# A change to a kernel

A Trainium2 kernel in raw Bass. Each change is traced through the code before it is run; then its result is given, and at the end why.

## The inputs

From the reference program:

~~~python
D_MODEL = 1024
BATCH = 1
SEQ = 512
DEPTH = 2
HEAD_DIM = 64
D_MIX = D_MODEL
N_HEADS_FOX = D_MIX // (2 * HEAD_DIM)
N_HEADS_DIL = D_MIX // (2 * HEAD_DIM)
D_FOX = N_HEADS_FOX * HEAD_DIM
D_DIL = N_HEADS_DIL * HEAD_DIM
N_IN = 4 * D_FOX + N_HEADS_FOX + 4 * D_DIL
PLE_DIM = 256
ROPE_THETA = 500000.0
ROPE_DIM = HEAD_DIM // 4
DILATED_PATTERNS = ((128, 1), (512, 4), (2048, 16))
BLOCK = 128
EPS = 1e-6
NEG = -1e30
FORGET_BIAS_INIT = 3.0
CHUNK = 64
N_MEM = 256
D_MIX_2 = D_MODEL
D_A = D_MIX_2 // 2
D_B = D_MIX_2 - D_A
HGRN_KDIM = 128
HGRN_HEADS = D_A // HGRN_KDIM
HGRN_VDIM = D_A // HGRN_HEADS
POOL_WINDOWS = (2, 4, 8, 16)
POOL_GROUPS = len(POOL_WINDOWS)
POOL_CH = D_B // POOL_GROUPS
D_IN = 4 * D_A + D_B
D_FF = ((8 * D_MODEL // 3) + 127) // 128 * 128
XA_HEADS = 4
XA_HEAD_DIM = D_MODEL // XA_HEADS
_drawn_inputs = setup_inputs
def setup_inputs(seed=0):
    out = dict(first_inputs(seed))
    for name, value in second_inputs(seed + 1).items():
        if name != "x":
            out[name + "_2"] = value
    return out
def setup_inputs(seed=0):
    import zlib
    import numpy as np
    out = dict(_drawn_inputs(seed))
    spreads = {}
    factors = {'b_f': 40.952,
     'qk_norm_g': 3.672,
     'ple_norm_g': 3.472,
     'xa_norm_2': 5.451,
     'mem_norm_2': 3.752}
    for name, (base, spread) in spreads.items():
        noise = np.random.default_rng([zlib.crc32(name.encode()), seed]).standard_normal(out[name].shape)
        drawn = base * np.exp(spread * noise) if base else spread * noise
        out[name] = __import__('jax').numpy.asarray(drawn.astype(out[name].dtype))
    for name, factor in factors.items():
        out[name] = (out[name] * factor).astype(out[name].dtype)
    return out
~~~

## The kernel

This version passes the check below. Parts that the changes do not touch are left out, as marked.

~~~python
from contextlib import ExitStack
import numpy as np
import concourse.bass as bass
from concourse import mybir
F32 = mybir.dt.float32
F32R = mybir.dt.float32r
I32 = mybir.dt.int32
U8 = mybir.dt.uint8
ALU = mybir.AluOpType
ACT = mybir.ActivationFunctionType
AX = mybir.AxisListType
P = 128
DEPTH = 2
SEQ = 512
NT = SEQ // P
D = 1024
# ... lines 17 to 27 left out
MT = NMEM // P
DFF = 2816
DA = 512
HH = 4
LEVELS = 7
# ... lines 33 to 38 left out
NCHUNK = DFF // 256
# ... lines 40 to 44 left out
HALFP = P // 2
def constants():
# ... lines 47 to 57 left out
    ident = np.eye(P, dtype=np.float32)
# ... lines 59 to 64 left out
    for n in range(LEVELS):
        m = P >> (n + 1)
        ref = (t // (2 * m)) * 2 * m + m - 1
        right = (t // m) % 2 == 1
# ... lines 69 to 72 left out
    after = (s > t).astype(np.float32)
    half = P // 2
# ... lines 75 to 88 left out
class Signal:
    def __init__(self, sem, base):
        self.sem, self.base = sem, base
    def at(self, n):
        return self.sem, self.base + n
class Signals:
    def __init__(self, nc, ctx):
        self.nc, self.ctx, self.sems, self.counts = nc, ctx, {}, {}
# ... lines 97 to 102 left out
class Memory:
    def __init__(self, nc):
        self.nc, self.top = nc, (nc.sbuf_base + 63) // 64 * 64
    def put(self, name, shape, dtype=F32):
        size = 4
        for n in shape[1:]:
            size *= n
        if dtype == U8:
            size //= 4
        h = self.nc.alloc_sbuf_tensor_at(name, shape, dtype, offset=self.top)
        self.top += (size + 63) // 64 * 64
        assert self.top <= self.nc.sbuf_usable_end, (name, self.top, self.nc.sbuf_usable_end)
        return h
# ... lines 116 to 134 left out
class Weights:
    def __init__(self, sig, raw, hi, lo, dram):
        self.raw, self.hi, self.lo, self.dram = raw, hi, lo, dram
        self.loaded = [sig(f"w_loaded{i}", 0) for i in range(2)]
        self.hi_done, self.lo_done, self.used = sig("w_hi_done", 0), sig("w_lo_done", 0), sig("w_used", 0)
        self.next, self.hi_next, self.lo_next = 0, 0, 0
        self.paired = {}
# ... lines 142 to 181 left out
        at = ("a12", "a11", "a22", "s1", "s3", "s2", "s4").index(name)
# ... lines 183 to 223 left out
    def split_lo(self, dve, g):
# ... lines 225 to 229 left out
        dve.tensor_tensor(self.lo[g % 2][:], self.raw[g % 2][:], self.hi[g % 2][:], ALU.subtract).then_inc(self.lo_done.sem, 1)
    def lo_quarter(self, dve, g, j):
        part = slice(j * 512, (j + 1) * 512)
        if j == 0:
            assert g == self.lo_next, g
            self.lo_next += 1
            dve.wait_ge(*self.hi_done.at(g + 1))
        i = dve.tensor_tensor(self.lo[g % 2][:, part], self.raw[g % 2][:, part], self.hi[g % 2][:, part], ALU.subtract)
        if j == 3:
            i.then_inc(self.lo_done.sem, 1)
    def ready(self, pe, g):
        pe.wait_ge(*self.lo_done.at(g + 1))
    def wait_used(self, eng, g):
        eng.wait_ge(*self.used.at(g + 1))
    def part(self, g, a, n):
        return self.hi[g % 2][:, a:a + n], self.lo[g % 2][:, a:a + n]
def split_products(pe, out, still, moving, first, last, onto=False):
# ... lines 247 to 250 left out
def tokens_block(pe, w, g, u, half, outs, nt=NT, ready=None, before=None):
    w.ready(pe, g)
    order = [(j, t) for j in range(4) for t in range(nt)] if ready else [(j, t) for t in range(nt) for j in range(4)]
    for j, t in order:
# ... lines 255 to 259 left out
        last = split_products(pe, outs(t), [x[:, k, t * P:(t + 1) * P] for x in u], w.part(g, j * 512, 512), k == 0, k == KD - 1)
    last.then_inc(w.used.sem, 1)
def features_block(pe, w, g, u, outs, ready=None, chunk_done=None, hooks={}):
    w.ready(pe, g)
    for f, k in [(f, k) for k in range(KD) for f in range(2)] if ready else [(f, k) for f in range(2) for k in range(KD)]:
        if ready and f == 0:
            ready(pe, k)
        last = split_products(pe, outs(f), w.part(g, k * 256 + f * P, P), [x[:, k, :] for x in u], k == 0, k == KD - 1)
        if chunk_done and f == 0 and k == KD - 1:
            last.then_inc(chunk_done.sem, 1)
        if (f, k) in hooks:
            hooks[f, k](pe)
    last.then_inc(w.used.sem, 1)
class Feed:
    def __init__(self, sig, k, u=None, gain=None, opening=False):
        self.k, self.u, self.gain = k, u, gain
        self.x = sig("x_done", 0 if opening else KD)
        self.hi, self.lo = (sig(n, KD if u else 0) for n in ("u_hi", "u_lo"))
        self.squared, self.summed = sig("x_squared", KD), sig("x_summed", KD - 1)
# ... lines 279 to 291 left out
    def split_lo(self, dve, c):
        dve.wait_ge(*self.hi.at(c + 1))
        dve.scalar_tensor_tensor(self.u[1][:, c, :], self.k.XT[:, c, :], self.gain(c), self.u[0][:, c, :],
                                 ALU.mult, ALU.subtract).then_inc(self.lo.sem, 1)
# ... lines 296 to 304 left out
class RowNorm:
    def __init__(self, sig, k, feed, bank=7, along=True, row_bank=None, negative=False):
        self.k, self.feed, self.bank, self.negative = k, feed, bank, negative
        self.row_bank = bank if row_bank is None else row_bank
        self.summed, self.mean_ready, self.root_ready, self.ready = (
            sig(f"rows_{n}", 1) for n in ("summed", "mean", "root", "ready"))
        self.turned, self.row_ready = (sig(f"rows_{n}", 1 if along else 0) for n in ("turned", "row"))
# ... lines 312 to 343 left out
class Opening(Stage):
    def __init__(self, sig, k, m, feed, ins):
        self.k, self.m, self.feed, self.ins = k, m, feed, ins
        self.x_arrived = [sig(f"x_arrived{c}", 16) for c in range(KD)]
        self.tables, self.small = sig("tables_arrived", 32), sig("small_arrived", 16 * 6)
        self.fa_hi, self.fa_lo = sig("fa_hi", 1), sig("fa_lo", 1)
        self.ident_arrived, self.gains_arrived = sig("ident_arrived", 16), sig("gains_arrived", 16)
        k.w.first_pieces(sig)
    def sync(self, sp):
# ... lines 353 to 362 left out
        sp.dma_start(k.ident[:], ins["ident"]).then_inc(self.ident_arrived.sem, 16)
# ... lines 364 to 388 left out
    def vector(self, dve):
# ... lines 390 to 400 left out
        dve.tensor_tensor(m.fa_both[:, :, NH:2 * NH], m.fa_raw[:], m.fa_both[:, :, 0:NH], ALU.subtract).then_inc(self.fa_lo.sem, 1)
class Angles(Stage):
    def __init__(self, sig, m, opening):
        self.m, self.tables, self.angles = m, opening.tables, sig("angles_ready", 2)
# ... lines 405 to 434 left out
class Residual(Stage):
    def __init__(self, sig, k, g0, u, feed, ready, aside=None, banks=(4, 5, 6, 7)):
        self.k, self.g0, self.u, self.feed, self.u_ready, self.aside, self.banks = k, g0, u, feed, ready, aside, banks
        self.first_done, self.turn, self.begun = sig("res_first", 3), None, 0
# ... lines 439 to 497 left out
            features_block(pe, self.k.w, self.g0 + b, self.u, lambda f: self.bank(2 * b + f),
                           ready=self.u_ready if b == 0 else None, chunk_done=self.first_done if b else None)
# ... lines 500 to 507 stand in the diff
    def hi_of(self, act, c):
        act.wait_ge(*self.turned.at(self.place(c)))
        act.activation(self.u[0][:, c, :], self.k.PS[:, self.BANKS[c], :], ACT.Copy).then_inc(self.hi.sem, 1)
    def lo_of(self, dve, c):
        dve.wait_ge(*self.hi.at(self.place(c)))
        dve.tensor_tensor(self.u[1][:, c, :], self.k.PS[:, self.BANKS[c], :], self.u[0][:, c, :], ALU.subtract).then_inc(self.lo.sem, 1)
    def tile(self, pe, c):
        earlier = [x for x in self.ORDER[:self.place(c) - 1] if self.BANKS[x] == self.BANKS[c]]
        if earlier:
# ... lines 517 to 524 stand in the diff
            self.tile(pe, c)
        out.tile(pe, 0, 7)
        pe.wait_ge(*self.rec.outread.at(HH))
        out.tile(pe, 1, 4)
        out.tile(pe, 0, 0)
        out.tile(pe, 0, 1)
        self.tile(pe, 3)
        out.tile(pe, 0, 2)
        out.tile(pe, 1, 5)
        out.tile(pe, 0, 3)
        for c in (6, 7, 0, 1, 2, 3):
            out.tile(pe, 1, c)
class TwoParts:
    def __init__(self, first, rest):
        self.first, self.rest = first, rest
    def __getitem__(self, at):
        return (self.first if at[1] < NT else self.rest)[at]
class HeadScores:
    def __init__(self, sig, k, m, mask):
        self.PS, self.m, self.mask = k.PS, m, mask
        self.scored, self.shifted, self.exped, self.turned = (
            sig(f"att_{n}", t) for n, t in (("scored", NH), ("shifted", NH), ("exped", NH * NT), ("turned", NH)))
        self.tops = sig("att_tops", NH)
        self.at = [k.PS[:, 1, 384:512], k.PS[:, 2, 0:256], k.PS[:, 1, 0:384], k.PS[:, 0, 0:512]]
    def products(self, pe, h):
# ... lines 550 to 554 left out
        i.then_inc(self.scored.sem, 1)
    def add_mask(self, dve, h):
        m = self.m
        dve.wait_ge(*self.scored.at(h + 1))
# ... lines 559 to 586 left out
class PairScores:
    def __init__(self, sig, k, m, mask):
        self.PS, self.m, self.mask = k.PS, m, mask
        self.scored, self.shifted, self.exped, self.turned = (
            sig(f"att_{n}", t) for n, t in (("scored", NH), ("shifted", NH), ("exped", NH * NT), ("turned", NH)))
        self.tops = sig("att_tops", NH // 2)
    def at(self, odd, t):
        bank, a = ((2, 384), (0, 0), (2, 0), (0, 0))[t]
        return self.PS[:, bank + odd, a:a + (t + 1) * P]
# ... lines 596 to 605 left out
    def next_products(self, pe, pair):
        self.product(pe, pair, 2)
        self.product(pe, pair, 0).then_inc(self.scored.sem, 1)
    def last_products(self, pe, pair):
        pe.wait_ge(*self.tops.at(pair + 1))
        self.product(pe, pair, 1).then_inc(self.scored.sem, 1)
# ... lines 612 to 616 left out
    def mask_tops(self, dve, pair):
        dve.wait_ge(*self.scored.at(2 * pair + 1))
# ... lines 619 to 625 left out
    def mask_last(self, dve, h):
        dve.wait_ge(*self.scored.at(2 * (h // 2) + 2))
# ... lines 628 to 656 left out
class HeadsProjection(Stage):
    def __init__(self, sig, k, m, g0, u, layer, dilated, scores, opening, rows=None, u_ready=None, mixed=None, rows_free=None):
        self.k, self.m, self.g0, self.u, self.layer, self.dilated = k, m, g0, u, layer, dilated
        self.scores, self.opening, self.rows, self.u_ready, self.mixed, self.rows_free = scores, opening, rows, u_ready, mixed, rows_free
# ... lines 661 to 695 left out
    def scalar(self, act):
        k, m, w, g0 = self.k, self.m, self.k.w, self.g0
# ... lines 698 to 704 left out
        def squares(j):
            act.wait_ge(*self.z_out.at(NT * (j + 1)))
            if self.mixed and j == 0:
                act.wait_ge(*self.mixed[0].at(self.mixed[1]))
# ... lines 709 to 712 left out
        def even_heads(j):
            act.wait_ge(*self.turned.at(j + 1))
            dst, src = self.heads(j, 0)
            act.activation(dst, src, ACT.Copy, scale=self.SCALES[j]).then_inc(self.even_copied.sem, 1)
# ... lines 717 to 768 left out
    def vector(self, dve):
        k, m, w, g0 = self.k, self.m, self.k.w, self.g0
# ... lines 771 to 802 left out
        def odd_heads(j):
            dve.wait_ge(*self.turned.at(j + 1))
            dst, src = self.heads(j, 1)
# ... lines 806 to 853 left out
        k, m, w, g0, u = self.k, self.m, self.k.w, self.g0, self.u
# ... lines 855 to 861 left out
        def project(part, half, bank, before=None):
# ... lines 863 to 934 left out
    def gate_piece(self, pe, n):
        f, half = n // 2, n % 2
# ... lines 937 to 943 left out
class Attention(Stage):
    def __init__(self, sig, k, m, scores, proj, dest, first):
        self.k, self.m, self.scores, self.proj, self.dest, self.first, self.follower = k, m, scores, proj, dest, first, None
        self.pt_act, self.pt_dve = sig("att_ptact", NH), sig("att_ptdve", NH)
        self.out_done, self.mixed = sig("att_out", PAIRS), sig("att_mixed", PAIRS)
        self.inverse, self.spread, self.weighed = sig("att_inverse", PAIRS), sig("att_spread", PAIRS), sig("att_weighed", PAIRS)
        self.widened = sig("att_widened", PAIRS)
        self.hi, self.lo = sig("mix_hi", PAIRS), sig("mix_lo", PAIRS)
# ... lines 952 to 984 left out
    def weigh(self, dve, pair):
        dve.wait_ge(*self.spread.at(pair + 1))
        dve.wait_ge(*self.proj.g_out.at(pair + 1))
        g = self.m.G[:, pair, :]
        dve.tensor_tensor(g, self.k.PS[:, self.SPREAD, :], g, ALU.mult).then_inc(self.weighed.sem, 1)
# ... lines 990 to 1060 left out
        proj = self.proj
# ... lines 1062 to 1140 left out
        scores, proj, follower = self.scores, self.proj, self.follower
# ... lines 1142 to 1172 left out
class PerLayer(Stage):
    def __init__(self, sig, k, m, g, layer, pT, p_free):
        self.k, self.m, self.g, self.layer, self.pT, self.p_free = k, m, g, layer, pT, p_free
        self.arrived, self.hi, self.lo = sig("p_arrived", 16), sig("p_hi", 1), sig("p_lo", 1)
        self.pair_done, self.copied = sig("ple_pair", 3), sig("ple_copied", 4)
# ... lines 1178 to 1212 left out
class Gate(Stage):
    def __init__(self, sig, k, m, g0, u, feed, u_ready, rows):
        self.k, self.m, self.g0, self.u, self.feed, self.u_ready, self.rows = k, m, g0, u, feed, u_ready, rows
        self.first_done, self.scaled, self.sig_done = sig("res_first", 4), sig("gate_scaled", KD), sig("gate_sig", KD)
# ... lines 1217 to 1267 left out
class FeedForward(Stage):
    def __init__(self, sig, k, m, g0, u, u_ready, rows, feed, incoming, T, aside=None):
        self.k, self.m, self.g0, self.u, self.u_ready, self.rows, self.feed, self.aside = k, m, g0, u, u_ready, rows, feed, aside
        self.incoming, self.T = incoming, T
        self.scaled, self.silu, self.weighed, self.gated, self.h_hi, self.h_lo = (
            sig(f"ff_{n}", NCHUNK) for n in ("scaled", "silu", "weighed", "gated", "h_hi", "h_lo"))
        self.last_first = sig("ff_last_first", 0 if feed.u else 1)
        self.pair_done, self.added = sig("ff_pair", 3 * NCHUNK), sig("ff_added", 4 * (NCHUNK - 1))
        self.end, self.floors = g0 + 3 * NCHUNK, None
        n = 2 * (NCHUNK - PLAIN)
        self.products, self.reads, self.first_copied = sig("heads_z_out_ff_products", 6 * n), sig("heads_v_out_ff_reads", 6 * n), sig("heads_g_out_ff_first_copied", n)
        self.gained, self.t_pool, self.t_dve = sig("heads_g_scaled_ff_gained", KD), sig("heads_normed_ff_t_pool", 2), sig("heads_turned_ff_t_dve", 2)
        self.t_hi, self.t_lo = sig("heads_even_copied_ff_t_hi", 4), sig("heads_odd_copied_ff_t_lo", 4)
        for c in range(PLAIN, NCHUNK):
            k.w.pair(sig, self.up(c))
            k.w.pair(sig, self.gate(c))
# ... lines 1284 to 1387 left out
    def vector(self, dve):
# ... lines 1389 to 1394 left out
        def first_sums(n, to):
# ... lines 1396 to 1403 left out
            dve.tensor_tensor(to[:, 1, 256:512], to[:, 1, 256:512], bank[3], ALU.subtract).then_inc(self.reads.sem, 1)
# ... lines 1405 to 1408 left out
        def last_sums(n, g, to):
# ... lines 1410 to 1415 left out
            dve.tensor_tensor(to[:, 0, 256:512], bank[3], to[:, 0, 256:512], ALU.subtract).then_inc(self.reads.sem, 1)
            dve.drain()
        def t_wide():
# ... lines 1419 to 1422 left out
            dve.tensor_tensor(T.wide[:, 3], self.gained_part(self.B21), T.wide[:, 2], ALU.subtract).then_inc(self.t_dve.sem, 1)
# ... lines 1424 to 1426 left out
        def gate_plain(c):
            w.wait_used(dve, self.gate(c))
            dve.wait_ge(*self.weighed.at(c + 1))
            dve.tensor_tensor(m.h[:], k.PS[:, 2:4, :], m.a[:], ALU.mult).then_inc(self.gated.sem, 1)
        def weigh(c):
            dve.wait_ge(*self.silu.at(c + 1))
            dve.tensor_tensor(m.a[:], m.a[:], R, ALU.mult).then_inc(self.weighed.sem, 1)
        def low(c):
            dve.wait_ge(*self.h_hi.at(c + 1))
            dve.tensor_tensor(m.h_lo[c % 2][:], m.h[:], m.h_hi[c % 2][:], ALU.subtract).then_inc(self.h_lo.sem, 1)
# ... lines 1437 to 1508 left out
        last = NCHUNK - 1
# ... lines 1510 to 1523 left out
        else:
# ... lines 1525 to 1529 left out
            for c in (KD - 2, KD - 1):
                if c == KD - 2:
                    dve.wait_ge(*self.last_first.at(1))
                else:
                    w.wait_used(dve, self.down(last))
# ... lines 1535 to 1600 left out
class SecondTables:
    def __init__(self, sig, m, ins):
        self.m, self.ins = m, ins
        self.arrived, self.masks_arrived = sig("tables2_arrived", 16), sig("masks_arrived", 16)
# ... lines 1605 to 1611 left out
class Floors:
    def __init__(self, proj):
        self.proj = proj
# ... lines 1615 to 1667 left out
class MixerProjection(Stage):
    def __init__(self, sig, k, m, g0, u, layer, u_ready, rows, ins, tables):
        self.k, self.m, self.g0, self.u, self.layer, self.u_ready, self.rows, self.ins, self.tables = (
            k, m, g0, u, layer, u_ready, rows, ins, tables)
        self.small, self.logits = sig("mixer_small", 16 * 4), sig("memory_arrived", 16)
        self.rmax, self.rexp, self.rsum = sig("mixer_rmax", 1), sig("mixer_rexp", 1), sig("mixer_rsum", 1)
        self.rln, self.zread, self.zmin = sig("mixer_rln", 1), sig("mixer_zread", 2 * NT), sig("mixer_zmin", NT)
# ... lines 1675 to 1681 stand in the diff
        sp.wait_ge(*self.k.w.used.at(self.g0 - 2))
        sp.dma_start(m.hnorm[:], ins["hgrn_norm"][l]).then_inc(self.small.sem, 16)
# ... lines 1684 to 1688 left out
    def scalar(self, act):
        k, m, w, g0 = self.k, self.m, self.k.w, self.g0
# ... lines 1691 to 1717 left out
        act.activation(m.t2[:], m.t2[:], ACT.Ln, bias=1.0).then_inc(self.ln2.sem, 1)
        w.split_hi(act, g0 + 6)
# ... lines 1720 to 1725 stand in the diff
        w.split_hi(act, g0 + 9)
        w.wait_used(act, g0 + 7)
        each(m.G, 4, ACT.Silu, k.rt).then_inc(self.silu.sem, 1)
        for g in range(4):
            act.wait_ge(*self.pooled.at(g + 1))
            act.activation(m.pT[:, g, :], k.PS[:, g, :], ACT.Copy).then_inc(self.pool_copied.sem, 1)
        w.split_hi(act, g0 + 10)
    def vector(self, dve):
        k, m, w, g0 = self.k, self.m, self.k.w, self.g0
# ... lines 1735 to 1758 left out
        dve.tensor_tensor(m.t2[:], m.t2[:], rows[1], ALU.subtract).then_inc(self.diff.sem, 1)
# ... lines 1760 to 1763 left out
        dve.tensor_tensor(m.LF[:], m.LF[:], m.t2[:], ALU.add).then_inc(self.lf.sem, 1)
        w.split_lo(dve, g0 + 6)
        w.split_lo(dve, g0 + 7)
# ... lines 1767 to 1772 stand in the diff
        w.split_lo(dve, g0 + 10)
    def tensor(self, pe):
        k, m, w, g0 = self.k, self.m, self.k.w, self.g0
        def project(part, half, bank, ready=None, before=None):
            tokens_block(pe, w, g0 + 2 * part + half, self.u, half, lambda t: k.PS[:, bank + t, :], ready=ready, before=before)
        project(0, 0, 0, ready=self.u_ready)
        project(0, 1, 0, before=lambda pe, t: self.rows.sums(pe) if t == 1 else None)
        self.rows.turn(pe)
        project(1, 0, 4, before=lambda pe, t: pe.wait_ge(*self.rows.row_ready.at(1)) if t == 3 else None)
# ... lines 1782 to 1791 left out
        for g in range(4):
            for t in range(NT):
                out = k.PS[:, g, t * P:(t + 1) * P]
                i = pe.matmul(out, m.U[:, t, g * P:(g + 1) * P], m.band(g, 1 if t else 0), start=True, stop=t == 0)
                if t:
                    i = pe.matmul(out, m.U[:, t - 1, g * P:(g + 1) * P], m.band(g, 2), start=False, stop=True)
            i.then_inc(self.pooled.sem, 1)
        pe.wait_ge(*self.silu.at(1))
        for half in range(2):
            features_block(pe, w, g0 + 8 + half, self.u, lambda f: k.PS[:, 4 + 2 * half + f, :])
# ... lines 1802 to 1808 stand in the diff
    def scalar(self, act):
# ... lines 1810 to 1834 stand in the diff
            dve.wait_ge(*self.suffix_exp.at(c + 1))
            dve.tensor_tensor(m.Kp[:, c, :], m.Kp[:, c, :], m.K[:, c, :], ALU.mult).then_inc(self.kp.sem, 1)
        dve.wait_ge(*self.proj.qread.at(HH))
# ... lines 1838 to 1844 stand in the diff
        dve.wait_ge(*self.dec_exp.at(1))
        dve.tensor_copy(m.St[:, 0, :], k.PS[:, 5, :]).then_inc(self.state_read.sem, 1)
        for c in (1, 2):
            dve.drain()
            for h in range(HH):
                cols = slice(h * P, (h + 1) * P)
# ... lines 1851 to 1853 left out
            i.then_inc(self.state_read.sem, 1)
    def tensor(self, pe):
        k, m, uh = self.k, self.m, self.u[0]
        for g in range(4):
            pe.wait_ge(*self.proj.pool_copied.at(g + 1))
            for t in range(NT):
                i = pe.matmul(k.PS[:, g, t * P:(t + 1) * P], m.pT[:, g, t * P:(t + 1) * P], m.pool_w[:, g * P:(g + 1) * P],
# ... lines 1861 to 1868 stand in the diff
            pe.matmul(k.PS[:, 4 + c, :], uh[:, 6, P:2 * P], late, start=False, stop=True).then_inc(self.suffix.sem, 1)
    def decays(self, pe):
        k, m = self.k, self.m
        for c in (1, 2):
            for h in range(HH):
                d = (c - 1) * HH + h
                i = pe.matmul(k.PS[:, 4, d:d + 1], m.LF[:, c, h * P:(h + 1) * P], k.ones[:], start=True, stop=True)
        i.then_inc(self.dec.sem, 1)
    def take_decays(self, act):
        act.wait_ge(*self.dec.at(1))
        act.activation(self.m.dec[:], self.k.PS[:, 4, 0:HH * 2], ACT.Exp).then_inc(self.dec_exp.sem, 1)
    def states(self, pe):
# ... lines 1881 to 1883 left out
        for c in range(NT - 1):
            for h in range(HH):
                cols = slice(h * P, (h + 1) * P)
                i = pe.matmul(k.PS[:, 5 + c, cols], m.Kp[:, c, cols], m.V[:, c, cols], start=True, stop=True)
        i.then_inc(self.outer.sem, 1)
class Recurrence(Stage):
    UNITS = 5
# ... lines 1891 to 1899 stand in the diff
    def right(ap, n, side=1):
        mm = P >> (n + 1)
        return ap.rearrange("p (b two m) -> p b two m", two=2, m=mm)[:, :, side, :]
    def gpsimd(self, pool):
        m, right = self.m, self.right
# ... lines 1905 to 1907 left out
        for h in range(HH):
            pool.wait_ge(*self.kcopied.at(h + 1))
            pool.wait_ge(*self.exped.at(NT * (h + 1)))
# ... lines 1911 to 1916 stand in the diff
            act.wait_ge(*self.kturned.at(h + 1))
            act.activation(m.Kf[h % 2][:], k.PS[:, 4, :], ACT.Copy).then_inc(self.kcopied.sem, 1)
        def exps(h, tiles):
            for c in tiles:
                act.wait_ge(*self.summed.at(NT * h + c + 1))
                b = 2 * (c % 2)
                act.activation(m.E[(h + 1) % 2][:, :, c * P:(c + 1) * P].rearrange("p l (a t) -> p a l t", a=2),
                               k.PS[:, b:b + 2, :].rearrange("p a (l t) -> p a l t", t=HALFP), ACT.Exp).then_inc(self.exped.sem, 1)
# ... lines 1925 to 1964 left out
    def norm(self, dve, n, heads):
# ... lines 1966 to 1969 left out
        for h in heads:
            part = m.mix[:, :, h * P:(h + 1) * P]
            rs = m.orstd[:, h * NT:(h + 1) * NT].unsqueeze(2).to_broadcast([P, NT, P])
            dve.tensor_tensor(part, part, rs, ALU.mult).then_inc(self.mixed.sem, 1)
    def vector(self, dve):
        k, m, right = self.k, self.m, self.right
        def weigh(h, levels):
            dve.wait_ge(*self.exped.at(NT * (h + 1)))
            E = m.E[(h + 1) % 2]
            for n in levels:
                e = right(E[:, n, :], n)
# ... lines 1981 to 1988 stand in the diff
            AT = m.AT[h % 2]
            for unit in range(self.UNITS):
                dve.wait_ge(*self.scored.at(self.UNITS * h + unit + 1))
                b = 5 + unit % 2
                for n in (2 * unit, 2 * unit + 1):
                    if n < LEVELS:
                        mm = P >> (n + 1)
                        a = (n % 2) * 256
                        dve.copy_predicated(right(AT[:].rearrange("p c t -> p (c t)"), n),
# ... lines 1998 to 2000 left out
                if unit == self.UNITS - 1:
                    dve.copy_predicated(AT[:].rearrange("p c t -> p (c t)"), m.masks[:, LEVELS * 256:], k.PS[:, b, :])
# ... lines 2003 to 2016 stand in the diff
        def finish(h):
            dve.wait_ge(*self.outsq.at(h + 1))
            dve.tensor_reduce(m.osum[:, h * NT:(h + 1) * NT], m.mix[:, :, h * P:(h + 1) * P], AX.X, ALU.add)
            dve.drain()
            dve.tensor_tensor(m.mix[:, :, h * P:(h + 1) * P], k.PS[:, 7, :].rearrange("p (c v) -> p c v", v=P),
                              m.G[:, :, h * P:(h + 1) * P], ALU.mult)
            dve.drain()
            dve.sem_inc(self.outread.sem, 1)
        dve.wait_ge(*self.zeroed.at(2))
        weigh(0, range(LEVELS))
# ... lines 2027 to 2036 stand in the diff
            keep(h)
        self.turn.lo_of(dve, 7)
        self.norm(dve, 0, (0, 1, 2))
        finish(HH - 1)
        self.invert(dve, 1)
        for c in (0, 1, 2):
            self.turn.lo_of(dve, c)
        self.norm(dve, 1, (3,))
        self.turn.lo_of(dve, 3)
    def tensor(self, pe):
        k, m, right, uh = self.k, self.m, self.right, self.u[0]
        def turn_keys(h):
# ... lines 2049 to 2056 left out
            i.then_inc(self.kturned.sem, 1)
        def sums(h, c):
# ... lines 2059 to 2062 left out
            pe.matmul(second, late, uh[:, 5, :], start=True, stop=False)
            pe.matmul(second[:, LEVELS * HALFP:], early, uh[:, 6, 2 * P:2 * P + HALFP], start=False, stop=True)
            pe.matmul(first, early, uh[:, 4, :], start=True, stop=True).then_inc(self.summed.sem, 1)
# ... lines 2066 to 2075 stand in the diff
                if unit < self.UNITS - 1:
                    for n in (2 * unit, 2 * unit + 1):
                        if n < LEVELS:
# ... lines 2079 to 2085 stand in the diff
                                      m.Q[:, h, c * P:(c + 1) * P], start=True, stop=True)
                i.then_inc(self.scored.sem, 1)
                if unit < 2 and 1 <= h < HH - 1:
                    sums(h + 1, 2 + unit)
                if unit == 3 and h < HH - 2:
# ... lines 2091 to 2095 left out
                if unit in (1, 3) and h == 3:
                    self.turn.out.tile(pe, 0, 4 if unit == 1 else 5)
                if unit == 2 and h == 3:
# ... lines 2099 to 2104 stand in the diff
                pe.wait_ge(*self.states.state_read.at(NT - 1))
            cols = slice(h * P, (h + 1) * P)
            for c in range(NT):
# ... lines 2108 to 2114 left out
        pe.wait_ge(*self.states.tables_hi.at(2))
# ... lines 2116 to 2123 left out
        for h in range(HH):
# ... lines 2125 to 2128 left out
            if h == 2:
                pe.wait_ge(*self.exped.at(NT * HH))
# ... lines 2131 to 2134 left out
class CrossProjection(Stage):
    def __init__(self, sig, k, m, g0, u, u_ready, rows, first, gain, mem_in):
        self.k, self.m, self.g0, self.u, self.u_ready, self.rows, self.first, self.gain, self.mem_in = (
            k, m, g0, u, u_ready, rows, first, gain, mem_in)
        self.mem_arrived, self.mem_hi, self.mem_lo = sig("memory_arrived", 16), sig("memory_hi", KD), sig("memory_lo", KD)
        once = 1 if first else 0
        self.mem_squared, self.mem_reduced, self.mem_summed = sig("memory_squared", once), sig("memory_reduced", once), sig("memory_summed", once)
        self.mem_mean, self.mem_root, self.mem_ready = sig("memory_mean", once), sig("memory_root", once), sig("memory_ready", once)
        self.mem_turned, self.mem_row = sig("memory_turned", once), sig("memory_row", once)
        self.q_copied, self.k_copied, self.v_copied = (sig(f"cross_{n}copied", 4) for n in "qkv")
        self.q_lo, self.k_hi, self.k_lo, self.v_lo = (
            sig(n, 4) for n in ("mixer_pooled", "mixer_pool_copied", "states_mapped", "states_mapped_read"))
# ... lines 2147 to 2153 left out
        k, m, w, g0 = self.k, self.m, self.k.w, self.g0
# ... lines 2155 to 2197 left out
    def vector(self, dve):
        k, m, w, g0 = self.k, self.m, self.k.w, self.g0
        def query_lo(b):
# ... lines 2201 to 2204 left out
            dve.scalar_tensor_tensor(m.q_lo[b // 2][:, 2 * (b % 2):2 * (b % 2) + 2, :], k.PS[:, j:j + 2, :], XD ** -0.5,
                                     m.q_hi[:, 2 * b:2 * b + 2, :], ALU.mult, ALU.subtract).then_inc(self.q_lo.sem, 1)
        def key_lo(b):
            dve.wait_ge(*self.k_hi.at(b + 1))
            dve.tensor_tensor(m.k_lo[:, 2 * b:2 * b + 2, :], m.kT[:, 2 * b:2 * b + 2, :], m.k_hi[:, 2 * b:2 * b + 2, :],
                              ALU.subtract).then_inc(self.k_lo.sem, 1)
        def value_lo(n):
            for t in range(MT):
                dve.wait_ge(*self.v_copied.at(MT * n + t + 1))
                part = slice(n * 512, (n + 1) * 512)
                dve.scalar_tensor_tensor(m.V_lo[:, t, part], k.PS[:, 4 + 2 * n + t, :], k.mem_rt[:, t:t + 1], m.V_hi[:, t, part],
                                         ALU.mult, ALU.subtract).then_inc(self.v_lo.sem, 1)
# ... lines 2217 to 2226 left out
        for c in range(KD):
            dve.wait_ge(*self.mem_hi.at(c + 1))
            dve.scalar_tensor_tensor(m.mem_lo[:, c, :], m.mem_raw[:, c, :], self.gain(c), m.mem_hi[:, c, :],
                                     ALU.mult, ALU.subtract).then_inc(self.mem_lo.sem, 1)
# ... lines 2231 to 2243 left out
        for b in range(4):
# ... lines 2245 to 2247 left out
            dve.tensor_tensor(m.kT[:, 2 * b:2 * b + 2, :], k.PS[:, j:j + 2, 0:NMEM],
                              k.mem_R[:].unsqueeze(1).to_broadcast([P, 2, NMEM]), ALU.mult).then_inc(self.k_copied.sem, 1)
# ... lines 2250 to 2261 left out
    def tensor(self, pe):
        k, m, w, g0 = self.k, self.m, self.k.w, self.g0
# ... lines 2264 to 2287 left out
        for n in range(2):
            for half in range(2):
                tokens_block(pe, w, g0 + 8 + 2 * n + half, um, half, lambda t: k.PS[:, 4 + 2 * n + t, :], nt=MT)
                if n == 0:
                    pe.wait_ge(*self.k_copied.at(3 + half))
                    pe.wait_ge(*self.k_lo.at(half + 1))
                    self.attend.scores(pe, half)
class CrossAttention(Stage):
    BANKS = (4, 4, 0, 2)
    def __init__(self, sig, k, m, u, proj):
        self.k, self.m, self.u, self.proj = k, m, u, proj
        proj.attend = self
        self.scored, self.max, self.exped = sig("att_scored", XH), sig("att_shifted", XH), sig("att_exped", NT * XH)
        self.p, self.turned, self.ptact = sig("cross_p", XH), sig("att_turned", XH), sig("att_ptact", MT * XH)
        self.ptdve, self.out, self.hi = sig("att_ptdve", MT * XH), sig("att_out", 2 * XH), sig("mix_hi", 2 * XH)
        self.lo = sig("mix_lo", 2 * XH)
# ... lines 2304 to 2310 left out
    def scalar(self, act):
        k, m = self.k, self.m
        for h in range(XH):
            act.wait_ge(*self.turned.at(h + 1))
            for j in range(MT):
                act.activation(m.P_hi[h % 2][:, j, :], k.PS[:, self.BANKS[h] + j, :], ACT.Copy).then_inc(self.ptact.sem, 1)
# ... lines 2317 to 2323 left out
    def maxes(self, dve, h):
        k, m = self.k, self.m
        dve.wait_ge(*self.scored.at(h + 1))
# ... lines 2327 to 2353 left out
    def scores(self, pe, h):
# ... lines 2355 to 2363 left out
        i.then_inc(self.scored.sem, 1)
# ... lines 2365 to 2395 left out
class Closing(Stage):
    def __init__(self, sig, k, rows, feed, out):
        self.k, self.rows, self.feed, self.out = k, rows, feed, out
        self.done, self.stored = sig("final_done", KD), sig("final_stored", 16 * KD)
# ... lines 2400 to 2447 left out
    mem.top = rows_at
    m.wide = [mem.put(f"wide{i}", [P, SEQ]) for i in range(2)]
    mem.top = big
    m.MT = [mem.put(f"mixT_{n}", [P, PAIRS, SEQ], F32R) for n in ("hi", "lo")]
    at = mem.top
    k.UB = (mem.put("uh_b", [P, KD, SEQ], F32R), mem.put("ul_b", [P, KD, SEQ], F32R))
    end = mem.top
    mem.top = at
    m.QT, m.KT = mem.put("QT", [HEAD + 2, NH, SEQ]), mem.put("KT", [HEAD + 2, NH, SEQ])
    assert mem.top <= end
    mem.top = at
# ... lines 2459 to 2462 left out
    mem.top = end
    m.V, m.G = mem.put("V1", [P, NT, NH * HEAD]), mem.put("G1", [P, NT, NH * HEAD])
    end = mem.top
    mem.top = end - 4 * NT * NH * HEAD * 2
    m.ple = mem.put("ple", [P, KD, SEQ])
    assert mem.top == end
    m.S = [mem.put(f"S{i}", [P, 1280]) for i in range(2)]
# ... lines 2470 to 2473 left out
    mem.top = end
# ... lines 2475 to 2478 left out
    mem.top = end
    m.p_raw = mem.put("p_raw", [P, 2, SEQ])
    m.p_hi, m.p_lo = mem.put("p_hi", [P, 2, SEQ], F32R), mem.put("p_lo", [P, 2, SEQ], F32R)
    m.sig = [mem.put(f"sig{i}", [P, SEQ]) for i in range(2)]
    assert mem.top <= big + 88 * 1024
    return m
def second_memory(mem, k, big, ua, rows_at):
# ... lines 2486 to 2488 left out
    m.level, m.after = m.table[:, 0:(LEVELS + 1) * P], m.table[:, (LEVELS + 1) * P:]
# ... lines 2490 to 2497 left out
    mem.top = at = big
    m.mix = mem.put("mix2", [P, NT, D])
    mem.top = at
    m.LFhi = mem.put("LF_hi", [P, NT, D], F32R)
    mem.top = at
# ... lines 2503 to 2505 left out
    mem.top = big + 72 * 1024
# ... lines 2507 to 2509 left out
    mem.top = rows_at
    k.w_S = mem.put("w_S", [P, 1536])
    mem.top = at
    m.q_hi = mem.put("q_hi", [P, KD, SEQ], F32R)
    mem.top = ub
    m.t1, m.t2, m.U = (mem.put(n, [P, NT, DA]) for n in ("t1", "t2", "U2"))
    m.one_less, m.pscale, m.hnorm = (mem.put(n, [P, DA]) for n in ("one_less", "pscale", "hnorm"))
    mem.top = ub
    m.pT, m.Kp = mem.put("pT", [P, 4, SEQ]), mem.put("Kp", [P, NT, DA])
    mem.top = ub
    m.E = [mem.put(f"E{i}", [P, LEVELS + 1, SEQ]) for i in range(2)]
    mem.top = ub + 32 * 1024
    shared = mem.top
    m.LF, m.K, m.V, m.G = (mem.put(n, [P, NT, DA]) for n in ("LF", "K2", "V2", "G2"))
# ... lines 2524 to 2526 left out
    mem.top = late
# ... lines 2528 to 2531 left out
    mem.top = shared
# ... lines 2533 to 2537 left out
    def combined(name, at):
        T = Box()
        mem.top = at
        T.hi = mem.put(f"{name}_hi", [P, 4, 4, 256], F32R)
        T.wide = mem.put(f"{name}_wide", [P, 4, 4, 256])
        mem.top = at + 16 * 1024
# ... lines 2544 to 2546 left out
    mem.top = shared
# ... lines 2548 to 2552 left out
    mem.top = ua + 24 * 1024
    m.q_lo.append(mem.put("q_lo1", [P, 4, SEQ], F32R))
    mem.top = ub
    m.kT = mem.put("kT", [P, KD, NMEM])
    m.k_lo, m.V_lo = mem.put("k_lo", [P, KD, NMEM], F32R), mem.put("V_lo", [P, MT, D], F32R)
    m.P_lo = [mem.put(f"P_lo{i}", [P, MT, SEQ], F32R) for i in range(2)]
    mem.top = ua
    m.mem_hi, m.mem_lo = mem.put("mem_hi", [P, KD, NMEM], F32R), mem.put("mem_lo", [P, KD, NMEM], F32R)
# ... lines 2561 to 2566 stand in the diff
    m.St = mem.put("St", [P, NT - 1, DA])
    return m
def mix_lo_ready(fox, dil):
    return lambda pe, c: pe.wait_ge(*(fox.lo.at(c + 1) if c < NT else dil.lo.at(c - NT + 1)))
def two_models(nc, ins, out):
    mem, k = Memory(nc), Box()
    k.PS = nc.alloc_psum_tensor("PS", [P, 8, 512], F32)
    ident = mem.put("ident", [P, P])
    k.ident = ident[:, :]
    k.ones = mem.put("ones", [P, 1])
# ... lines 2577 to 2580 left out
    mem.top = (mem.top + 2047) // 2048 * 2048
    k.XT = mem.put("XT", [P, KD, SEQ])
    ua = mem.top
    k.UA = (mem.put("uh_a", [P, KD, SEQ], F32R), mem.put("ul_a", [P, KD, SEQ], F32R))
    raw, hi, lo = ([mem.put(f"w_{n}{i}", [P, BLK], t) for i in range(2)] for n, t in (("raw", F32), ("hi", F32R), ("lo", F32R)))
    big = mem.top
    mem.top = big + 88 * 1024
# ... lines 2588 to 2594 left out
    mem.top = free
    m2 = second_memory(mem, k, big, ua, rows_at)
# ... lines 2597 to 2603 left out
    with ExitStack() as ctx:
        sig = Signals(nc, ctx)
        k.w = Weights(sig, raw, hi, lo, ins["weights"])
        k.w.hi2, k.w.lo2, k.w.S = k.w_hi2, k.w_lo2, k.w_S
# ... lines 2608 to 2612 left out
        for layer in range(DEPTH):
# ... lines 2614 to 2625 left out
            mixed = [TwoParts(a, b) for a, b in zip(m1.MT, k.UA)]
# ... lines 2627 to 2638 left out
        for layer in range(DEPTH):
# ... lines 2640 to 2642 left out
            front = FeedForward(sig, k, m2, g0, u, u_ready, rows, feed, incoming, m2.TA if layer else m2.TB, None if layer else tables)
            rows = RowNorm(sig, k, feed, negative=True)
            proj = MixerProjection(sig, k, m2, g0 + 33, k.UA, layer, feed.ready, rows, ins, tables)
            front.floors = Floors(proj)
            stages.append(front)
            states = PoolAndStates(sig, k, m2, proj, k.UA, tables)
# ... lines 2649 to 2655 stand in the diff
            cross = CrossProjection(sig, k, m2, g0 + 47, k.UB, feed.ready, rows, layer == 0, gain2(layer, 3), ins["mem"])
            attend = CrossAttention(sig, k, m2, k.UA, cross)
            feed = Feed(sig, k, k.UB, gain2(layer, 4))
            attend.follower = Residual(sig, k, g0 + 59, k.UA, feed, attend.ready)
# ... lines 2660 to 2664 left out
        stages.append(Closing(sig, k, RowNorm(sig, k, feed, bank=1), feed, out))
# ... lines 2666 to 2705 left out
def kernel(**inputs):
# ... lines 2707 to 2728 left out
    keys, values = a["xa_wkv_2"][:, :, 0:D], a["xa_wkv_2"][:, :, D:]
# ... lines 2730 to 2757 left out
~~~

## The check

Each version is built for the chip and then run in the instruction-level simulator with its race detector on. The run must end, and the outputs must be finite and agree with the reference within bounds. A version can fail by a data race, a semaphore race, a deadlock, NaN or inf, wrong values, a read of memory that it has not written, or a refusal by the build. The simulator fills memory that was never written with NaN and refuses most reads of bytes that still belong to an earlier tile. The race detector takes semaphore waits and drains, with what follows from them, as order. Queue order serves between TensorE's matmuls and transposes, except in the row-tile case below; on another engine it does not order a compute instruction's write after an earlier compute instruction's read, whatever the distance. It also counts as data races, when nothing orders them, two engines on one PSUM bank and 32-partition quadrant, reads included; two matmuls from different row tiles of one tiling mode into one bank and quadrant; and two Pool instructions in which different Q7 cores both read or both write the same 16 partitions, the cores being counted from each operand's start partition. A wait on an engine's compute instruction covers its earlier compute instructions. Most reads of SBUF or PSUM bytes last written under another tensor's name are refused, padding included.

## Change 1, to the kernel above

~~~diff
--- before.py
+++ after.py
@@ -500,8 +500,8 @@
 class TurnByTiles(Stage):
     ORDER = (4, 5, 6, 7, 0, 1, 2, 3)
     BANKS = (1, 2, 5, 0, 0, 1, 2, 0)
-    def __init__(self, sig, k, src, u, rec):
-        self.k, self.src, self.u, self.rec, self.out = k, src, u, rec, None
+    def __init__(self, sig, k, src, pooled, u, rec):
+        self.k, self.src, self.pooled, self.u, self.rec, self.out = k, src, pooled, u, rec, None
         self.turned, self.hi, self.lo = sig("mix_turned", KD), sig("mix_hi", KD), sig("mix_lo", KD)
     def place(self, c):
         return self.ORDER.index(c) + 1
@@ -517,8 +517,9 @@
             pe.wait_ge(*self.lo.at(self.place(earlier[-1])))
         if c < NT:
             pe.wait_ge(*self.rec.mixed.at(c + 1))
+        src, a = (self.src, c * P) if c < NT else (self.pooled, (c - NT) * P)
         for t in range(NT):
-            i = pe.transpose(self.k.PS[:, self.BANKS[c], t * P:(t + 1) * P], self.src[:, t, c * P:(c + 1) * P], self.k.ident)
+            i = pe.transpose(self.k.PS[:, self.BANKS[c], t * P:(t + 1) * P], src[:, t, a:a + P], self.k.ident)
         i.then_inc(self.turned.sem, 1)
     def finish(self, pe, out):
         for c in (0, 1, 2):
@@ -1675,7 +1676,8 @@
         self.ln1, self.ln2, self.diff = sig("mixer_ln1", 1), sig("mixer_ln2", 1), sig("mixer_diff", 1)
         self.vread, self.uread, self.silu = sig("mixer_vread", 1), sig("mixer_uread", 1), sig("mixer_silu", 1)
         self.lf, self.pooled, self.pool_copied = sig("mixer_lf", 1), sig("mixer_pooled", 4), sig("mixer_pool_copied", 4)
-        self.qread, self.hnorm, self.lf_hi = sig("mixer_qread", NT), sig("mixer_hnorm", 1), sig("heads_fa_row", 3)
+        self.qread, self.hnorm, self.lf_hi = sig("mixer_qread", NT), sig("mixer_hnorm", 1), sig("heads_fa_row", 2)
+        self.lf_lo = sig("states_lf_lo", 1)
     def sync(self, sp):
         m, ins, l = self.m, self.ins, self.layer
         self.k.w.load_upto(sp, self.g0 + 3)
@@ -1720,6 +1722,7 @@
         w.split_hi(act, g0 + 7)
         act.wait_ge(*self.lf.at(1))
         act.activation(m.LFhi[0:HALFP, :, 0:DA], m.LF[0:HALFP], ACT.Copy).then_inc(self.lf_hi.sem, 1)
+        act.activation(m.LFhi[HALFP:P, :, DA:], m.LF[HALFP:P], ACT.Copy).then_inc(self.lf_hi.sem, 1)
         w.wait_used(act, g0 + 5)
         each(m.U, 0, ACT.Copy, k.rt).then_inc(self.uread.sem, 1)
         w.split_hi(act, g0 + 8)
@@ -1767,6 +1770,8 @@
         dve.wait_ge(*self.lf_hi.at(1))
         dve.tensor_tensor(m.LFhi[HALFP:P, :, 0:DA], m.LF[0:HALFP], m.LFhi[0:HALFP, :, 0:DA], ALU.subtract)
         w.split_lo(dve, g0 + 8)
+        dve.wait_ge(*self.lf_hi.at(2))
+        dve.tensor_tensor(m.LFhi[0:HALFP, :, DA:], m.LF[HALFP:P], m.LFhi[HALFP:P, :, DA:], ALU.subtract).then_inc(self.lf_lo.sem, 1)
         w.split_lo(dve, g0 + 9)
         dve.wait_ge(*self.silu.at(1))
         dve.tensor_tensor(m.G[:], m.G[:], m.hnorm[:].unsqueeze(1).to_broadcast(full), ALU.mult).then_inc(self.hnorm.sem, 1)
@@ -1802,7 +1807,7 @@
 class PoolAndStates(Stage):
     def __init__(self, sig, k, m, proj, u, tables):
         self.k, self.m, self.proj, self.u, self.tables = k, m, proj, u, tables
-        self.tables_hi, self.lf_lo, self.state_read = sig("heads_fa_turned", 2), sig("states_lf_lo", 2), sig("states_state_read", NT - 1)
+        self.tables_hi, self.state_read = sig("heads_fa_turned", 2), sig("states_state_read", NT - 1)
         self.mapped, self.mapped_read, self.suffix = sig("states_mapped", 4), sig("states_mapped_read", 4), sig("states_suffix", NT)
         self.suffix_exp, self.kp, self.dec = sig("states_suffix_exp", NT), sig("states_kp", NT - 1), sig("states_dec", 1)
         self.dec_exp, self.outer = sig("states_dec_exp", 1), sig("states_outer", 1)
@@ -1810,25 +1815,20 @@
         k, m, uh = self.k, self.m, self.u[0]
         act.wait_ge(*self.tables.arrived.at(16))
         k.w.wait_used(act, self.proj.g0 + 9)
-        act.activation(uh[:, 6, 2 * P:2 * P + HALFP], k.ones[:].to_broadcast([P, HALFP]), ACT.Copy)
         act.activation(uh[:, 6, 0:2 * P], m.after, ACT.Copy).then_inc(self.tables_hi.sem, 1)
-        for a in (0, 2):
-            act.activation(self.u[1][HALFP:P, a:a + 2, :], m.LF[HALFP:P, a:a + 2, :], ACT.Copy).then_inc(self.proj.lf_hi.sem, 1)
         for h in range(HH):
             act.activation(m.Q[:, h, :], k.PS[:, 4 + h, :], ACT.Copy).then_inc(self.proj.qread.sem, 1)
+        act.activation(uh[:, 6, 2 * P:2 * P + HALFP], k.ones[:].to_broadcast([P, HALFP]), ACT.Copy)
         act.activation(uh[:, 4:6, :].rearrange("p a n -> p (a n)"), m.level, ACT.Copy).then_inc(self.tables_hi.sem, 1)
         for c in range(NT):
             act.wait_ge(*self.suffix.at(c + 1))
             act.activation(m.Kp[:, c, :], k.PS[:, 4 + c, :], ACT.Exp).then_inc(self.suffix_exp.sem, 1)
     def vector(self, dve):
         k, m = self.k, self.m
-        for a in (0, 2):
-            dve.wait_ge(*self.proj.lf_hi.at(2 + a // 2))
-            dve.tensor_tensor(self.u[1][0:HALFP, a:a + 2, :], m.LF[HALFP:P, a:a + 2, :], self.u[1][HALFP:P, a:a + 2, :],
-                              ALU.subtract).then_inc(self.lf_lo.sem, 1)
+        k.w.wait_used(dve, self.proj.g0 + 9)
         for g in range(4):
             dve.wait_ge(*self.mapped.at(g + 1))
-            dve.tensor_tensor(m.mix[:, :, DA + g * P:DA + (g + 1) * P], k.PS[:, g, :].rearrange("p (t n) -> p t n", n=P),
+            dve.tensor_tensor(m.pooled[:, :, g * P:(g + 1) * P], k.PS[:, g, :].rearrange("p (t n) -> p t n", n=P),
                               m.pscale[:, g * P:(g + 1) * P].unsqueeze(1).to_broadcast([P, NT, P]), ALU.mult)\
                .then_inc(self.mapped_read.sem, 1)
         for c in range(NT - 1):
@@ -1838,7 +1838,7 @@
         dve.tensor_tensor(m.Q[:], m.Q[:], k.R[:].unsqueeze(1).to_broadcast([P, HH, SEQ]), ALU.mult)
         dve.drain()
     def parts(self, c):
-        return self.m.LFhi[:, c, 0:DA], self.u[1][:, c, :]
+        return self.m.LFhi[:, c, 0:DA], self.m.LFhi[:, c, DA:]
     def take_states(self, dve):
         k, m = self.k, self.m
         dve.wait_ge(*self.outer.at(1))
@@ -1861,8 +1861,8 @@
                               start=True, stop=True)
             i.then_inc(self.mapped.sem, 1)
         pe.wait_ge(*self.tables_hi.at(1))
+        pe.wait_ge(*self.proj.lf_lo.at(1))
         for c in range(NT):
-            pe.wait_ge(*self.lf_lo.at(1 + c // 2))
             pe.wait_ge(*self.proj.qread.at(c + 1))
             early, late = self.parts(c)
             pe.matmul(k.PS[:, 4 + c, :], uh[:, 6, 0:P], early, start=True, stop=False)
@@ -1891,9 +1891,9 @@
     def __init__(self, sig, k, m, states, u, tables):
         self.k, self.m, self.states, self.u, self.tables = k, m, states, u, tables
         U = self.UNITS
-        self.mixed, self.keysweighed, self.kturned = sig("rec_mixed", NT), sig("rec_keysweighed", HH * LEVELS), sig("rec_kturned", HH)
+        self.mixed, self.keysweighed, self.kturned = sig("rec_mixed", NT), sig("rec_keysweighed", HH * (LEVELS + 1)), sig("rec_kturned", HH)
         self.kcopied, self.summed, self.exped = sig("rec_kcopied", HH), sig("rec_summed", NT * HH), sig("rec_exped", NT * HH)
-        self.weighed, self.scored, self.kept = sig("rec_weighed", HH * U), sig("rec_scored", U * HH), sig("rec_kept", U * HH)
+        self.weighed, self.scored, self.kept = sig("rec_weighed", HH * (U - 1)), sig("rec_scored", U * HH), sig("rec_kept", U * HH)
         self.out, self.outsq, self.outread = sig("rec_out", HH), sig("rec_outsq", HH), sig("rec_outread", HH)
         self.zeroed, self.mean, self.rstd = sig("rec_zeroed", 2), sig("rec_mean", 2), sig("rec_rstd", 2)
     @staticmethod
@@ -1911,6 +1911,10 @@
             for n in range(LEVELS):
                 e = right(m.E[(h + 1) % 2][:, n, :], n, 0)
                 pool.tensor_tensor(e, e, right(m.Kf[h % 2][:], n, 0), ALU.mult).then_inc(self.keysweighed.sem, 1)
+            if h == 0:
+                pool.wait_ge(*self.weighed.at(1))
+            e = m.E[(h + 1) % 2][:, LEVELS, :]
+            pool.tensor_tensor(e, e, m.Q[:, h, :], ALU.mult).then_inc(self.keysweighed.sem, 1)
     def scalar(self, act):
         k, m = self.k, self.m
         def keys(h):
@@ -1981,8 +1985,6 @@
                 i = dve.tensor_tensor(e, e, right(m.Q[:, h, :], n), ALU.mult)
                 if n % 2 or n == LEVELS - 1:
                     i.then_inc(self.weighed.sem, 1)
-            if LEVELS - 1 in levels:
-                dve.tensor_tensor(E[:, LEVELS, :], E[:, LEVELS, :], m.Q[:, h, :], ALU.mult).then_inc(self.weighed.sem, 1)
         def keep(h):
             if h >= 2:
                 dve.wait_ge(*self.out.at(h - 1))
@@ -2003,14 +2005,11 @@
                 dve.drain()
                 dve.sem_inc(self.kept.sem, 1)
                 last = h == HH - 1
-                if h and unit == 0:
-                    if not last:
-                        finish(h - 1)
-                    weigh(h, (4, 5))
                 if h and unit == 1:
-                    weigh(h, (6,))
-                    if last:
-                        finish(h - 1)
+                    finish(h - 1)
+                if h in (1, 2) and unit == 3:
+                    for j in (2 * h - 2, 2 * h - 1):
+                        k.w.lo_quarter(dve, self.turn.out.g0 + 1, j)
                 if last and unit == 3:
                     self.invert(dve, 0)
                     self.turn.lo_of(dve, 6)
@@ -2027,10 +2026,7 @@
         self.states.take_states(dve)
         for h in range(HH):
             if h:
-                weigh(h, range(4))
-            if h in (1, 2):
-                for j in (2 * h - 2, 2 * h - 1):
-                    k.w.lo_quarter(dve, self.turn.out.g0 + 1, j)
+                weigh(h, range(LEVELS))
             if h == 3:
                 self.turn.lo_of(dve, 4)
                 self.turn.lo_of(dve, 5)
@@ -2066,10 +2062,11 @@
         def scores(h):
             W = m.E[(h + 1) % 2]
             for unit in range(self.UNITS):
-                pe.wait_ge(*self.weighed.at(self.UNITS * h + unit + 1))
+                if unit < self.UNITS - 1:
+                    pe.wait_ge(*self.weighed.at((self.UNITS - 1) * h + unit + 1))
                 if h == 0 and unit < 2:
                     pe.wait_ge(*self.states.state_read.at(unit + 1))
-                pe.wait_ge(*self.keysweighed.at(LEVELS * h + min(2 * unit + 2, LEVELS)))
+                pe.wait_ge(*self.keysweighed.at((LEVELS + 1) * h + min(2 * unit + 2, LEVELS)))
                 if self.UNITS * h + unit >= 2:
                     pe.wait_ge(*self.kept.at(self.UNITS * h + unit - 1))
                 b = 5 + unit % 2
@@ -2079,7 +2076,9 @@
                             for c in range(NT):
                                 tile = W[:, n, c * P:(c + 1) * P]
                                 a = (n % 2) * 256 + c * 64
-                                i = pe.matmul(k.PS[:, b, a:a + 64], tile, right(tile, n), start=True, stop=True)
+                                for half in range(2 if n else 1):
+                                    keys = slice(half * 64, half * 64 + 64)
+                                    i = pe.matmul(k.PS[keys, b, a:a + 64], tile[:, keys], right(tile, n), start=True, stop=True)
                 else:
                     for c in range(NT):
                         i = pe.matmul(k.PS[:, b, c * P:(c + 1) * P], m.Kf[h % 2][:, c * P:(c + 1) * P],
@@ -2099,6 +2098,7 @@
                     self.turn.tile(pe, 7)
         def outputs(h):
             pe.wait_ge(*self.kept.at(self.UNITS * (h + 1)))
+            pe.wait_ge(*self.keysweighed.at((LEVELS + 1) * (h + 1)))
             if h:
                 pe.wait_ge(*self.outread.at(h))
             else:
@@ -2561,6 +2561,8 @@
     m.mem_raw, m.mem_sq = mem.put("mem_raw", [P, KD, NMEM]), mem.put("mem_sq", [P, KD, NMEM])
     mem.top = ua
     m.squares = [mem.put(f"square{c}", [P, SEQ]) for c in range(1, KD)]
+    mem.top = ua + 16 * 1024
+    m.pooled = mem.put("pooled", [P, NT, DA])
     mem.top = ua + 24 * 1024
     m.Q = mem.put("Q2", [P, HH, SEQ])
     mem.top = rows_at
@@ -2649,7 +2651,7 @@
             rec = Recurrence(sig, k, m2, states, k.UA, tables)
             feed = Feed(sig, k, k.UB, gain2(layer, 2))
             out2 = Residual(sig, k, g0 + 43, k.UA, feed, None, banks=(4, 3, 6, 7))
-            rec.turn = out2.turn = TurnByTiles(sig, k, m2.mix, k.UA, rec)
+            rec.turn = out2.turn = TurnByTiles(sig, k, m2.mix, m2.pooled, k.UA, rec)
             rec.turn.out = out2
             stages += [proj, states, rec, out2.turn, out2]
             rows = RowNorm(sig, k, feed, along=False)
~~~

### Trace

1. Hunks in order.
- TurnByTiles: takes `pooled`; tiles 4..7 read `pooled[:, t, (c-4)*P...]`, tiles 0..3 read `mix2`.
- MixerProjection: `lf_hi` total 3 to 2, new `lf_lo` total 1; ACT writes `LFhi[64:128, :, DA:]`, DVE writes `LFhi[0:64, :, DA:]`.
- PoolAndStates: the old low/late split in `u[1][:, 0:4]` is removed; the ones copy moves after the Q copies; DVE gains `wait_used(g0+9)` and writes `m.pooled`; `parts` and the PE waits change.
- Recurrence signals: `keysweighed` 28 to 32, `weighed` 20 to 16.
- Pool takes over `E[:, LEVELS] * Q[:, h]`.
- DVE: that product removed; `finish(h-1)` always after unit 1; `lo_quarter` after unit 3; `weigh(h, range(LEVELS))` whole.
- PE: new counts, level matmuls split into key halves, `outputs` waits on `keysweighed`.
- Memory: `pooled` at `ua + 16K`, 8 KiB; constructor call changed.

2. Map of UA. A chunk is 512*4 = 2 KiB. `uh_a` is ua..ua+16K, `ul_a` is ua+16K..32K. So `pooled` is `ul_a` chunks 0..3, and `m.Q` at ua+24K is chunks 4..7: `Q[:, h, :]` has exactly the bytes of `u[1][:, 4+h, :]`. `mix2` and `LF_hi` share bytes at `big`; the late operand now uses the right halves, where nothing writes mix any more.

3. LFhi counts. `lf_hi` gets two ACT increments in MixerProjection and none elsewhere in the print: 2 matches. DVE waits for 2 before subtracting and raises `lf_lo` once. Could DVE block ACT? ACT makes the second copy directly after the first, before `uread`, and DVE's preceding `split_lo(g0+8)` needs only ACT's later `split_hi(g0+8)`. No cycle appears. Both DVE inputs start at partition 64, one quadrant. PE waits `lf_lo.at(1)`, which covers the earlier DVE write of `LFhi[64:128, :, 0:DA]` too. Rows hi/lo keep the old arrangement in both operands.

4. Tables. `uh[:, 6, 2P:2P+64]` is now written after Q's copies but before the second `tables_hi`. The suffix sums read only columns 0..255 of chunk 6; `sums` comes after `tables_hi.at(2)`. Ordered.

5. `pooled`. Is PE still reading `ul_a` when DVE writes chunks 0..3? DVE's `wait_used(dve, g0 + 9)` follows the last block that reads it. Its readers are tiles 4..7 on PE, long after PE has waited on later DVE increments such as `weighed`. `lo_of(0)` overwrites chunk 0 after hi, after `turned` of place 5, which is after tile 7's transposes in PE order. Closed. `squares` ends at ua+14K.

6. `weighed`. Increments at n = 1, 3, 5, 6: four a head, 16 in all. PE at h=0 unit 0 waits 1; h=1 unit 3 waits 8; h=3 unit 3 waits 16. Unit 4 waits nothing here, but reads `Kf` and `Q`: the seventh `keysweighed` of the head covers ACT's `Kf` through Pool, and unit 3's wait covers Q. `keysweighed`: eight a head; unit 4 of h=3 waits 24+7 = 31; `outputs(3)` waits 32.

7. Key halves. For n=0 only partitions 0..63 of bank 5 columns 0..255 are written; DVE's predicated copy then finds old suffix/outer results in 64..127. Are they unwritten? Banks 5..7 were filled by suffix and outer products, so they are finite, and level 0 pairs right-half queries with keys 0..63, so a correct mask skips the rest. For n>=1 both halves are written: 64 stationary columns to output partitions 0 or 64, contraction 128, so column tiles rather than row tiles. Each product opens and closes itself, so the cleared written-bits lose no partial sum.

8. DVE moves. `finish(h-1)` after unit 1 reads bank 7; score banks are 5 and 6; h=3 already had this place. PE's `outputs(h)` needs `outread.at(h)`, met within head h's keep, which needs only scores. The weights' quarters 0,1 at h=1 and 2,3 at h=2 still run in order. `weigh(h)` has the same `exped` wait as before.

9. Pool's new product, start side. At h=0 it waits `weighed.at(1)`; DVE's Q scaling and its drain precede that increment. E is covered by `exped`. The write to `E[:, LEVELS]` is ordered before `outputs(h)` by `keysweighed.at(8*(h+1))`.

10. Pool's new product, end side: who next overwrites `Q[:, h]`? `lo_of(dve, 4+h)` writes `u[1][:, 4+h]`, the same bytes (step 2). Previously DVE did this read itself, behind which PE's unit-4 wait on `weighed` also sat.
- h=0, 1: `lo_of(4)`, `lo_of(5)` come at h=3, after `finish(1)`, which waited `outsq.at(2)`, after `outputs(1)`, after `keysweighed` 16. Ordered.
- h=2: `lo_of(6)` is at h=3 unit 3, after `finish(2)` at unit 1 waited `outsq.at(3)`; that needs `outputs(2)` and `keysweighed` 24. Ordered.
- h=3: `lo_of(dve, 7)` stands right after the loop, before `finish(3)`. Its wait is `hi.at(4)`.

11. Follow h=3. `hi.at(4)` comes from ACT after `turned.at(4)`, from `tile(pe, 7)`, which by the line numbers directly follows `if unit == 2 and h == 3`. At that point PE has waited for `keysweighed` 24+6 = 30. DVE's `keep(3)` waits `scored` up to 20; PE's unit 4 waited 31. Pool's Q read is number 32. `keep(3)`'s `out.at(2)` and `finish(2)`'s `outsq.at(3)` concern earlier heads. Only `outputs(3)` waits 32, and DVE learns of it first in `finish(3)`, after `lo_of(7)` and `norm`.

12. Could ACT supply the edge, by squaring head 3 (after `out.at(4)`) before `hi_of(7)`? ACT's order there is left out. Neither printed wait in `hi_of` or `lo_of` requires it, and DVE's placing of `lo_of(7)` ahead of `finish(3)` suggests `hi_of(7)` comes earlier on ACT.

13. Weighing. The remaining counts, banks and new tensor close. The open access is Pool reading `Q[:, 3, :]` against DVE writing `ul_a[:, 7, :]`: on the printed lines nothing orders them, since 31 is awaited where 32 is the reader. The forecast is a data race in SBUF, with the left-out ACT order as the only likely rescue.

Verdict before the run: it fails with a data race (chance of passing: 27 in 100).

### Result

The version failed with a data race.

~~~text
RaceCondition: Single-core race (core 0)
WRITE(ul_a_62) without proper synchronization with prior op READ(Q2_222) which is Pool instruction #133, but this WRITE is only synchronized with Pool instructions through #132.
Prior Instruction I-27008 :  PL TensorTensor out=[dt.float32@E0_172_set+3584:[[4096, 128], [1, 512]]] in=[dt.float32@E0_172_set+3584:[[4096, 128], [1, 512]], dt.float32@Q2_222_set+1536:[[2048, 128], [1, 512]]] op=AluOpType.mult  update:S[rec_keysweighed]++1
Current Instruction I-5880 : DVE TensorTensor wait:S[mix_hi]>=20 out=[dt.float32r@ul_a_62_set+3584:[[4096, 128], [1, 512]]] in=[dt.float32@PS_set:[[4096, 128], [1, 512]], dt.float32r@uh_a_61_set+3584:[[4096, 128], [1, 512]]] op=AluOpType.subtract  update:S[mix_lo]++1
~~~

## Trying a fix

Steps 11 and 13 found it: Pool #133, the READ of `Q2_222` at +1536, is head 3's `keysweighed` increment 32; the DVE WRITE to `ul_a_62` at +3584 is `lo_of(dve, 7)`, covered only through #132, increment 31. The writer must wait for 32.

~~~diff
--- before.py
+++ after.py
@@ -2032,4 +2032,5 @@
                 self.turn.lo_of(dve, 5)
             keep(h)
+        dve.wait_ge(*self.keysweighed.at((LEVELS + 1) * HH))
         self.turn.lo_of(dve, 7)
         self.norm(dve, 0, (0, 1, 2))
~~~

The wait asks for 8 * 4 = 32, the declared total, so Pool's last read of `Q` precedes the overwrite. Pool's last product needs only head 3's `exped` and `kcopied`, already needed by `keep(3)`, so no cycle arises. The next layer's increments follow the counted ones on Pool. Tiles 4 to 6 are already ordered by `finish`. What remains is a hidden fault after this point, such as the half-written level 0 scores giving wrong values; that seems unlikely. Chance of passing: 88 in 100.

The patched version passed the check.

The run confirms that the wait for 32 removes the reported race and that no deadlock, wrong value or further race shows; the patched version was not run on a chip. The patch cures the fault: the overwrite now follows the last read of `Q`. It gives up the overlap of Pool's last product with `lo_of(dve, 7)` and what DVE does after it. That tiles 4 to 6 are ordered by `finish` rests on left-out lines, in which ACT must raise `outsq` after PE's outputs of that head; the passing run agrees with it. No run tested the change's other hunks alone.

## Why change 1 failed

The rule that decides the case, from the Trainium skill's architecture overview, is that engines run in parallel and only semaphores order them. Before the change DVE read `Q` itself and raised `weighed`; PE's unit-4 wait for 5 * 3 + 5 = 20 passed that on through `scored` to `keep(3)`, ahead of `lo_of(dve, 7)`. A chip is exposed too: Pool could read residual values as Q of head 3.

The trace in hindsight. The forecast of the change was right, with the same pair. Steps 2, 10 and 11 decided it, and their arithmetic holds: 24 + 6 = 30 at unit 2, 8 * 3 + 7 = 31 at unit 4, 8 * 4 = 32 for the reader. One reason in step 8 is too narrow: head h's `keep` does not need only scores, since from h = 2 it waits for `out.at(h - 1)`, and the `finish(h - 1)` inside it waits for `outsq.at(h)`. These concern earlier heads, so the conclusion stands. Step 7 names the old contents of bank 5 rightly for head 0 only: from head 1 on, partitions 64..127 hold the previous head's unit-4 scores, since that unit also writes bank 5. These are written too and the mask has to skip them in the same way, so its conclusion stands as well. Step 12 left open whether left-out ACT lines supply the edge; the message settles that they do not. The pass of the patched version agrees with the trace on the remaining places in the simulator: `pooled`, the `LFhi` halves, the key halves and the moved `finish`.

To carry over. When a read moves to another engine, find every later writer of the same bytes under any overlapping name, and check that its waits, directly or through other engines, reach at least the count of that very read and not only the one before it.
